# A change to a kernel

A Trainium2 kernel in Tile. Each change is traced through the code before it is run; then its result is given, and at the end why.

## The inputs

From the reference program:

~~~python
D_MODEL = 1024
BATCH = 1
SEQ = 128
DEPTH = 2
DEC_BATCH = 1
DEC_SEQ = 1024
PAST_LEN = 128
GRID_W = 64
HD = 64
SCALE = 1.0 / math.sqrt(HD)
BLK = 128
H_A = 8
KV_A = 2
G_A = H_A // KV_A
WINDOW = 128
D_A = H_A * HD
D_LRU = 512
LRU_BLOCKS = 8
LRU_BW = D_LRU // LRU_BLOCKS
CONV_W = 4
LRU_C = 8.0
H_C = 4
DV_C = 2 * HD
D_C = H_C * DV_C
N_BRANCH = 3
ROPE_BASE = 10000.0
ROPE_FREQS = HD // 4
EPS = 1e-6
SPLIT_SIZES = (D_A, KV_A * HD, KV_A * HD, D_A,
               D_LRU, D_LRU,
               H_C * 2 * HD, H_C * 2 * HD, D_C, D_C,
               N_BRANCH * D_MODEL)
IN_COLS = sum(SPLIT_SIZES)
kernel_name = "hybrid_dit_swa_rglru_diffattn_step"
~~~

The reference program's inputs, by name, type and shape:

~~~text
x_prompt: float32 [1, 128, 1024]
x_sample: float32 [1, 1024, 1024]
cache_a_k: float32 [1, 2, 128, 2, 64]
cache_a_v: float32 [1, 2, 128, 2, 64]
cache_c_k: float32 [1, 2, 128, 4, 2, 64]
cache_c_v: float32 [1, 2, 128, 4, 128]
state_lru: float32 [1, 2, 2, 512]
c: float32 [1, 1024]
c_ctx: float32 [1024]
norm_g: float32 [2, 1024]
mod_w: float32 [2, 1024, 3072]
mod_b: float32 [2, 3072]
w_in: float32 [2, 1024, 7424]
qn_a: float32 [2, 64]
kn_a: float32 [2, 64]
sink_a: float32 [2, 8]
conv_w: float32 [2, 4, 512]
conv_b: float32 [2, 512]
lru_wa: float32 [2, 2, 8, 64, 64]
lru_ba: float32 [2, 2, 512]
lru_wx: float32 [2, 2, 8, 64, 64]
lru_bx: float32 [2, 2, 512]
lru_lam: float32 [2, 2, 512]
qn_c: float32 [2, 64]
kn_c: float32 [2, 64]
lam_q1: float32 [2, 64]
lam_k1: float32 [2, 64]
lam_q2: float32 [2, 64]
lam_k2: float32 [2, 64]
subln_c: float32 [2, 128]
w_br_a: float32 [2, 512, 1024]
w_br_b: float32 [2, 512, 1024]
w_br_c: float32 [2, 512, 1024]
w_out: float32 [2, 1024, 1024]
~~~

## The kernel

This version passes the check below. Parts that the changes do not touch are left out, as marked.

~~~python
import math
from contextlib import ExitStack
import numpy as np
import concourse.bass as bass
import concourse.tile as tile
from concourse import mybir
from concourse._compat import with_exitstack
F32 = mybir.dt.float32
F32R = mybir.dt.float32r
I32 = mybir.dt.int32
AF = mybir.ActivationFunctionType
ALU = mybir.AluOpType
AX = mybir.AxisListType
DM = 1024
DEPTH = 2
NTOK = 1152
NT = 9
KT = 8
EPS = 1e-6
NEG = -1.0e30
HPO = 2000
TPO = 1500
MPO = 0
MPW = -1000
MPP = 1600
LPO = 2500
MLAG = 1
LAG2 = (7, 8)
MODN = (10, 13, 16, 19)
LRUN = (0, 2, 4, 5)
STO = 12
MODW = ((0, 1), (0, 4), (0, 7), (1, 1), (1, 4), (1, 7), (2, 1), (2, 4))
WUK = 1
XPOS = 1
XT = 'EDT'
XT3 = 'ET'
BGQ = (2, 2, 2, 3, 2, 1)
BG0 = (6, 2, 2, 1, 1, 0)
BGA = (3, 2, 2, 2, 2, 2)
RINGS = {"S": 26, "P": 7, "T": 2, "Q": 2, "W": 7, "D": 3, "E": 2, "cx": 1, "tab": 1}
CQA, CKA, CVA, CGA, CXB, CGB, CQC, CKC, CVC, CGC, CMG = (
    0, 512, 640, 768, 1280, 1792, 2304, 2816, 3328, 3840, 4352)
R_NG, R_MB, R_CW, R_CB, R_BA, R_BX, R_LM, R_ST, R_SL = 0, 8, 32, 48, 52, 60, 68, 76, 84
@with_exitstack
def hybrid_dit_kernel(ctx, tc, I, O):
    nc = tc.nc
    PSUM = bass.MemoryType.PSUM
    big = ctx.enter_context(tc.tile_pool(name="big", bufs=1))
    psp = ctx.enter_context(tc.tile_pool(name="ps", bufs=1, space=PSUM))
    drp = ctx.enter_context(tc.tile_pool(name="dr", bufs=1, space=bass.MemoryType.DRAM))
    PSB = {"s": 4, "t": 3, "o": 1}
    def ps(tag, *shape):
        return psp.tile([128] + list(shape), F32, tag=tag, name="ps_" + tag, bufs=PSB[tag])
    def tl(tag, *shape, bufs=1):
        return big.tile([128] + list(shape), F32, tag=tag, name=tag, bufs=bufs)
    def al(tag, name, *shape):
        return big.tile([128] + list(shape), F32, tag=tag, name=name, bufs=RINGS[tag])
    def r(ap):
        return ap.bitcast(F32R)
    def bc(ap, axis, n):
        sl = [slice(None)] * axis + [None]
        ap = ap[tuple(sl)]
        shp = list(ap.shape)
        shp[axis] = n
        return ap.to_broadcast(shp)
    V, A, Pq, T = nc.vector, nc.scalar, nc.gpsimd, nc.tensor
    def dma(out, in_):
        nc.sync.dma_start(out=out, in_=in_)
    def acopy(out, in_, scale=1.0):
        A.activation(out=out, in_=in_, func=AF.Copy, scale=scale)
    def tt(e, out, a, b, op):
        e.tensor_tensor(out=out, in0=a, in1=b, op=op)
    def ts(e, out, a, s1, op0, s2=None, op1=None):
        if op1 is None:
            e.tensor_scalar(out=out, in0=a, scalar1=s1, scalar2=None, op0=op0)
        else:
            e.tensor_scalar(out=out, in0=a, scalar1=s1, scalar2=s2, op0=op0, op1=op1)
    def stt(out, a, s, b, op0, op1):
        V.scalar_tensor_tensor(out=out, in0=a, scalar=s, in1=b, op0=op0, op1=op1)
    ident = tl("ident", 128)
    one = tl("one", 1)
    xres = drp.tile([NT, 128, DM], F32, name="xres")
    osp = [drp.tile([4, 128, NTOK], F32, name=f"osp{b}") for b in range(3)]
    xsp, gsp = (drp.tile([4, 128, NTOK], F32, name=n) for n in ("xsp", "gsp"))
    V.memset(one, 1.0)
    def rsqrt(x, n, scale, eps=None):
# ... lines 87 to 95 left out
        for _ in range(3):
# ... lines 97 to 99 left out
        return y
    def split(hi, lo, raw, eh="A", el="P"):
        if eh == "A":
            acopy(r(hi), raw)
        else:
            V.tensor_copy(r(hi), raw)
        tt(Pq if el == "P" else V, r(lo), raw, hi, ALU.subtract)
    def ws_load(wcols, kt):
        raw = al("W", "wsraw", kt, 128)
        wcols(raw)
        hi, lo = al("W", "wsh", kt, 128), al("W", "wsl", kt, 128)
        split(hi, lo, raw)
        return hi, lo
    def w_in_cols(l, c0):
        def f(lo):
            dma(lo, I["w_in"][l, :, c0:c0 + 128].rearrange("(k p) n -> p k n", p=128))
        return f
    def mm3(out, lh, ll, rh, rl, first, last):
        T.matmul(out=out, lhsT=r(lh), rhs=r(rh), start=first, stop=False)
        T.matmul(out=out, lhsT=r(lh), rhs=r(rl), start=False, stop=False)
        T.matmul(out=out, lhsT=r(ll), rhs=r(rh), start=False, stop=last)
    class Lay:
        pass
    def hchunk(L, c, k):
        return L.hh[k][:, 3 * c:3 * c + 3, :], L.hl[k][:, 3 * c:3 * c + 3, :]
    def ws_chunk(L, hi, lo, c):
        p = ps("s", 384)
        for k in range(KT):
            a, b = hchunk(L, c, k)
            mm3(p, hi[:, k, :], lo[:, k, :], a, b, k == 0, k == KT - 1)
        return p
    def ws_gemm(L, wcols, consume):
        hi, lo = ws_load(wcols, KT)
        for c in range(3):
            consume(c, ws_chunk(L, hi, lo, c))
    def layer_vectors(l):
        D = Ls[l].D = Lay()
# ... lines 137 to 159 left out
    def layer_scalars(D):
# ... lines 161 to 170 left out
        V.tensor_reduce(out=lamc[:, 0:2], in_=pr, axis=AX.X, op=ALU.add)
# ... lines 172 to 184 left out
        t0, t1, t2, t3 = (lnt[:, i, :] for i in range(4))
# ... lines 186 to 192 left out
        NS = 9
        ts(V, t3, t2, 1.0 / (2 * NS + 1), ALU.mult, 1.0 / (2 * NS - 1), ALU.add)
        for n in range(NS - 2, -1, -1):
            tt(V, t3, t3, t2, ALU.mult)
            ts(V, t3, t3, 1.0 / (2 * n + 1), ALU.add)
        tt(V, t3, t3, t1, ALU.mult)
        ts(V, t3, t3, 2.0, ALU.mult)
        ts(V, t0, lm, -1.0, ALU.mult, 0.0, ALU.max)
# ... lines 201 to 203 left out
    def silu_c():
# ... lines 205 to 207 left out
        dma(rows[8:16, :], I["c_ctx"].rearrange("(k n) -> k n", n=128))
        p = ps("t", 128)
        T.transpose(p, rows, ident)
        cv, th, sc = tl("cv", 2, 8), tl("thc", 2, 8), tl("sc", 8, 2)
        V.tensor_copy(cv.rearrange("p s k -> p (s k)"), p[:, 0:16])
# ... lines 213 to 215 left out
        return sc
    def mod_rows(D, b0, n):
        pr = ps("s", 128 * n)[0:2, :]
        for k0 in range(0, KT, 2):
            w = al("S", "modw", 2, 128 * n)
            dma(w, I["mod_w"][D.l, k0 * 128:(k0 + 2) * 128, b0 * 128:(b0 + n) * 128].rearrange("(k p) n -> p k n", p=128))
            for k in (k0, k0 + 1):
                T.matmul(out=pr, lhsT=sc[:, k, :], rhs=w[:, k - k0, :], start=(k == 0), stop=(k == KT - 1))
            if k < KT - 1:
                yield
        row = al("D", "mrow", 128 * n)[0:2, :]
        acopy(row, pr)
        p = ps("t", n, 2)
        for b in range(n):
            T.transpose(p[:, b, :], row[:, 128 * b:128 * b + 128], ident[0:2, 0:2])
        for s in range(2):
            tt(V, D.modt[:, b0:b0 + n, s], p[:, :, s], D.cols[:, R_MB + b0:R_MB + b0 + n], ALU.add)
        yield
    def mod_chunk(D, b0, n, tag):
        acc = al(tag, "macc", 2, 128 * n)
        m = 3 if tag == "S" else 2
        for k0 in range(0, KT, m):
            k1 = min(k0 + m, KT)
            w = al(tag, "modw", k1 - k0, 128 * n)
            dma(w, I["mod_w"][D.l, k0 * 128:k1 * 128, b0 * 128:(b0 + n) * 128].rearrange("(k p) n -> p k n", p=128))
            for k in range(k0, k1):
                for s in range(2):
                    c = sc[:, k, s:s + 1]
                    if k == 0:
                        ts(V, acc[:, s, :], w[:, k - k0, :], c, ALU.mult)
                    else:
                        stt(acc[:, s, :], w[:, k - k0, :], c, acc[:, s, :], ALU.mult, ALU.add)
        with tc.high_priority(offset=MPP):
            p = ps("t", n, 2)
            for b in range(n):
                for s in range(2):
                    T.matmul(out=p[:, b, s:s + 1], lhsT=acc[:, s, b * 128:(b + 1) * 128], rhs=one,
                             start=True, stop=True)
            for s in range(2):
                tt(V, D.modt[:, b0:b0 + n, s], p[:, :, s], D.cols[:, R_MB + b0:R_MB + b0 + n], ALU.add)
    def mod_gs(D, k0, k1):
        for s in range(2):
            stt(D.gs[:, s, k0:k1], D.modt[:, 8 + k0:8 + k1, s], 1.0, D.cols[:, R_NG + k0:R_NG + k1],
                ALU.add, ALU.mult)
    def alloc_h(L):
        hs = [al("S", "h", 9, 128) for _ in range(2 * KT)]
        L.hh, L.hl = hs[0::2], hs[1::2]
    def to_h(L, c, k, xn, tags):
        D = L.D
        p = ps(tags[k % len(tags)], 3, 128)
        for t in range(3):
            T.transpose(p[:, t, :], xn(t, k), ident)
        for (t0, t1, s) in (((0, 1, 1), (1, 3, 0)) if c == 0 else ((0, 3, 0),)):
            if k % 4 == 3:
                ts(V, p[:, t0:t1, :], p[:, t0:t1, :], D.gs[:, s, k:k + 1], ALU.mult, D.modt[:, k, s:s + 1], ALU.add)
            else:
                A.activation(out=p[:, t0:t1, :], in_=p[:, t0:t1, :], func=AF.Identity,
                             scale=D.gs[:, s, k:k + 1], bias=D.modt[:, k, s:s + 1])
        a, b = hchunk(L, c, k)
        split(a, b, p, "A", "V")
    def load_unit_consts(L):
        l = L.l
        tab = tl("tab", 20, 64)
        L.cos, L.sin, L.gain = tab[:, 0:8], tab[:, 8:16], tab[:, 16:20]
        dma(L.cos, I["ropecos"].rearrange("(i p) n -> p i n", p=128))
        dma(L.sin, I["ropesin"].rearrange("(i p) n -> p i n", p=128))
        for i, nm in enumerate(("qn_c", "kn_c", "qn_a", "kn_a")):
            dma(L.gain[:, i, :], I[nm][l:l + 1, :].to_broadcast([128, 64]))
    def load_wu(L, groups, early=False):
        src = I["w_in"][L.l].rearrange("(k p) n -> p k n", p=128)
        raws, w = [], []
        def conv(raw):
            m = raw.shape[1]
            hi, lo = al("W", "uwh", m, 384), al("W", "uwl", m, 384)
            split(hi, lo, raw, "A", "P")
            return [(hi[:, j, :], lo[:, j, :]) for j in range(m)]
        for k0 in (0, 3, 6):
            m = min(3, KT - k0)
            raw = al("W", "wuraw", m, 384)
            for g, c0 in enumerate(groups):
                dma(raw[:, :, 128 * g:128 * g + 128], src[:, k0:k0 + m, c0:c0 + 128])
            raws.append(raw)
            if not early:
                w += conv(raws.pop())
        for raw in raws:
            w += conv(raw)
        return w
    def tok_gemm(L, i, w):
        p = ps("s", 384)
        for k in range(KT):
            mm3(p, L.hh[k][:, i, :], L.hl[k][:, i, :], w[k][0], w[k][1], k == 0, k == KT - 1)
        return p
    def qk_rows(L, i0, pss, gains, dsts, eng=None):
        Pe = eng or Pq
        nt, nh = len(pss), 2 * len(gains)
        raw, tmp = al("D", "qkraw", nt, nh, 64), al("D", "qktmp", nt, nh, 64)
        rs = tl("qkss", 12, bufs=2)[:, 0:nt * nh]
        f2 = lambda ap: ap.rearrange("p t h d -> p (t h) d")
        for t in range(nt):
            acopy(raw[:, t, :, :], pss[t][:, 0:64 * nh].rearrange("p (h d) -> p h d", d=64))
        A.activation(out=tmp, in_=raw, func=AF.Square)
        V.tensor_reduce(out=rs, in_=f2(tmp), axis=AX.X, op=ALU.add)
        y = rsqrt(rs, nt * nh, 1.0 / 64)
        tt(V, f2(raw), f2(raw), bc(y, 2, 64), ALU.mult)
        g0 = 0
        while g0 < len(gains):
            g1 = g0
            while g1 < len(gains) and gains[g1] == gains[g0]:
                g1 += 1
            hs = slice(2 * g0, 2 * g1)
            g = L.gain[:, gains[g0], :][:, None, None, :].to_broadcast([128, nt, 2 * (g1 - g0), 64])
            tt(Pe, raw[:, :, hs, :], raw[:, :, hs, :], g, ALU.mult)
            g0 = g1
        t0 = 1 if i0 == 0 else 0
        n = nt - t0
        b0 = i0 + t0 - 1
        ra = raw.rearrange("p t h (a s f) -> p t h a s f", a=2, s=2)
        ta = tmp.rearrange("p t h (a s f) -> p t h a s f", a=2, s=2)
        sa = L.sin.rearrange("p i (a s f) -> p i a s f", a=2, s=2)
        for t in range(t0, nt):
            for s in range(2):
                sinb = sa[:, i0 + t - 1, None, :, s, :].to_broadcast([128, nh, 2, 16])
                tt(Pe, ta[:, t, :, :, s, :], ra[:, t, :, :, 1 - s, :], sinb, ALU.mult)
        cosb = L.cos[:, b0:b0 + n, None, :].to_broadcast([128, n, nh, 64])
        tt(Pe, raw[:, t0:nt, :, :], raw[:, t0:nt, :, :], cosb, ALU.mult)
        for g, dst in enumerate(dsts):
            hs = slice(2 * g, 2 * g + 2)
            if dst is None:
                dst = raw[:, :, hs, :]
            elif t0:
                Pe.tensor_copy(dst[:, 0, :, :], raw[:, 0, hs, :])
            tt(Pe, dst[:, t0:nt, :, :], raw[:, t0:nt, hs, :], tmp[:, t0:nt, hs, :], ALU.add)
        return raw
    def put_k(d0, d1, p):
        lo, up = slice(0, 64), slice(64, 128)
        acopy(r(d0[lo]), p[lo])
        acopy(r(d1[up]), p[up])
        tt(V, r(d0[up]), p[lo], d0[lo], ALU.subtract)
        tt(V, r(d1[lo]), p[up], d1[up], ALU.subtract)
    def q_conv(src, nb):
        e = al("E", "qdup", nb, 2, 64)
        V.tensor_copy(e[:, :, 0, :], src)
        acopy(e[:, :, 1, :], src)
        q = al("Q", "qhl", 2, nb, 128)
        p = ps("t", nb, 128)
        for b in range(nb):
            T.transpose(p[:, b, :], e[:, b, :, :].rearrange("p s d -> p (s d)"), ident)
        acopy(r(q[:, 0]), p)
        tt(V, r(q[:, 1]), p, q[:, 0], ALU.subtract)
        return q
    def gate_silu(L, c0, put):
        gate = al("S", "gate", NTOK)
        def f(c, p):
            t = al("D", "gt", 384)
            A.activation(out=t, in_=p, func=AF.Tanh, scale=0.5)
            stt(gate[:, c * 384:(c + 1) * 384], t, 1.0, p, ALU.add, ALU.mult)
        hi, lo = ws_load(w_in_cols(L.l, c0), KT)
        put(gate)
        for c in range(3):
            f(c, ws_chunk(L, hi, lo, c))
            yield
    class Unit:
        pass
    def c_groups(h):
        return [CQC + 128 * h, CKC + 128 * h, CVC + 128 * h]
    def qkv_gemm(L, u, w, gains, okey, oval, eng=None):
        u.q, u.kr, u.vr = al("S", "uq", 9, 2, 64), al("S", "ukr", 9, 2, 64), al("S", "uvr", 9, 128)
        for i0 in range(0, 9, 3):
            pss = []
            for t in range(3):
                p = tok_gemm(L, i0 + t, w)
                acopy(u.vr[:, i0 + t, :], p[:, 256:384])
                pss.append(p)
                if t < 2:
                    yield
            ii = slice(i0, i0 + 3)
            qk_rows(L, i0, pss, gains, [u.q[:, ii, :, :], u.kr[:, ii, :, :]], eng)
            if i0 == 0:
                dma(okey, u.kr[:, 0, :, :])
                dma(oval, u.vr[:, 0, :])
            yield
    def k_conv(u, cache, kdst):
        kc = al("E", "kc", 128)
        dma(kc, cache)
        kt = lambda i: u.kr[:, i, :, :].rearrange("p h d -> p (h d)")
        for c in range(3):
            p = ps("t", 3, 128)
            for t in range(3):
                b = 3 * c + t
                T.transpose(p[:, t, :], kt(b + 1) if b < 8 else kc, ident)
            for d0, d1, s, n in kdst(3 * c, 3):
                put_k(d0, d1, p[:, s:s + n, :])
        p = ps("t", 128)
        T.transpose(p, kt(0), ident)
        u.x = al("cx", "xkv", 4, 128)
        u.xk = [u.x[:, 0], u.x[:, 1]]
        put_k(u.xk[0], u.xk[1], p)
    def v_conv(u, cache, pair=False):
        u.xv = [u.x[:, 2], u.x[:, 3]]
        u.v = [al("S", "uv", 9, 128) for _ in range(2)]
        vc = al("E", "vc", 128)
        dma(vc, cache)
        for dst, src in (([v[:, 0:8, :] for v in u.v], u.vr[:, 1:9, :]),
                         ([v[:, None, :] for v in u.xv], u.vr[:, 0:1, :]),
                         ([v[:, 8:9, :] for v in u.v], vc[:, None, :])):
            if pair:
                for m in range(2):
                    split(dst[m][:, :, 0:64], dst[m][:, :, 64:128], src[:, :, 64 * m:64 * m + 64], "V", "P")
            else:
                split(dst[0], dst[1], src, "V", "P")
    def c_kconv(L, u, h):
        u.k = [al("S", "ck", 9, 128) for _ in range(2)]
        k_conv(u, I["cache_c_k"][0, L.l, :, h, :, :].rearrange("t m d -> t (m d)"),
               lambda b0, n: [(u.k[0][:, b0:b0 + n, :], u.k[1][:, b0:b0 + n, :], 0, n)])
    def c_probs(L, u, i, q, t):
        sm = tl("csm", 16, bufs=3)
        mx = sm[:, 0:6].rearrange("p (a b) -> p a b", a=2)
        m, nm = sm[:, 6:8], sm[:, 8:10]
        l1, al_ = sm[:, 10:11], sm[:, 11:12]
        Ss = []
        for mp in range(2):
            S = al("P", "P", 1152)
            Ss.append(S)
            qh, ql = r(q[:, 0, 2 * t + mp, :]), r(q[:, 1, 2 * t + mp, :])
            for c in range(3 if i else 1):
                n = 384 if i else 128
                kk = r(u.k[mp][:, 3 * c:3 * c + 3, :] if i else u.xk[mp])
                p = ps("s", n)
                T.matmul(out=p, lhsT=qh, rhs=kk, start=True, stop=False)
                T.matmul(out=p, lhsT=ql, rhs=kk, start=False, stop=True)
                V.tensor_scalar(out=S[:, n * c:n * c + n], in0=p, scalar1=1.0, scalar2=NEG,
                                op0=ALU.mult, op1=ALU.max, accum_out=mx[:, mp, c:c + 1])
        n = 1152 if i else 128
        if i:
            V.tensor_reduce(out=m, in_=mx, axis=AX.X, op=ALU.max)
            ts(V, nm, m, -0.125, ALU.mult)
        else:
            ts(V, nm, mx[:, :, 0], -0.125, ALU.mult)
        l0 = u.l0[:, i:i + 1]
        for mp, acc in ((1, l1), (0, l0)):
            A.activation(out=Ss[mp][:, 0:n], in_=Ss[mp][:, 0:n], func=AF.Exp, scale=0.125,
                         bias=nm[:, mp:mp + 1], accum_out=acc)
        V.reciprocal(al_, l1)
        stt(al_, l0, L.D.lamc[:, 3:4], al_, ALU.mult, ALU.mult)
        stt(Ss[0][:, 0:n], Ss[1][:, 0:n], al_, Ss[0][:, 0:n], ALU.mult, ALU.add)
        return Ss[0]
    def c_pv(L, u, tiles, Ps):
        w = 128 * len(tiles)
        nb = 1 if tiles[0] == 0 else 9
        po = ps("o", w)
        for b0 in range(0, nb, 2):
            n = min(2, nb - b0)
            p = ps("t", n, w)
            for b in range(n):
                for j, Pm in enumerate(Ps):
                    T.transpose(p[:, b, j * 128:(j + 1) * 128], Pm[:, (b0 + b) * 128:(b0 + b + 1) * 128], ident)
            pt = al("T", "PT", 2, n, w)
            th, tlo = pt[:, 0], pt[:, 1]
            acopy(r(th), p)
            tt(V, r(tlo), p, th, ALU.subtract)
            for b in range(n):
                kb = b0 + b
                vh, vl = u.xv if nb == 1 else (u.v[0][:, kb, :], u.v[1][:, kb, :])
                mm3(po, vh, vl, th[:, b, :], tlo[:, b, :], kb == 0, kb == nb - 1)
        acopy(u.o[:, tiles[0] * 128:tiles[0] * 128 + w], po)
    def c_finish(L, u, h):
        sq = al("T", "sq", 1152)
        A.activation(out=sq, in_=u.o, func=AF.Square)
        p = ps("t", 9)
        for i in range(9):
            T.matmul(out=p[:, i:i + 1], lhsT=sq[:, i * 128:(i + 1) * 128], rhs=one, start=True, stop=True)
        e2 = tl("e2", 9)
        stt(e2, u.l0, EPS, u.l0, ALU.mult, ALU.mult)
        y = rsqrt(p, 9, 1.0 / 128, e2)
        for c in range(3):
            pb = ps("t", 3, 128)
            for t in range(3):
                i = 3 * c + t
                T.matmul(out=pb[:, t, :], lhsT=y[:, i:i + 1].to_broadcast([128, 128]), rhs=ident, start=True, stop=True)
            oc = u.o[:, c * 384:(c + 1) * 384].rearrange("p (t n) -> p t n", t=3)
            stt(oc, oc, L.D.sub1, pb, ALU.mult, ALU.mult)
            tt(Pq, u.o[:, c * 384:(c + 1) * 384], u.o[:, c * 384:(c + 1) * 384],
               u.gate[:, c * 384:(c + 1) * 384], ALU.mult)
        dma(osp[2][h], u.o)
    KROW = ((0, 1, 8, 2, 3, 8, 4, 5, 6), (5, 6, 7, 8))
    WIN = ((0, 0, 3, 2), (0, 0, 4, 0), (0, 1, 4, 0), (0, 3, 4, 0),
           (0, 4, 4, 0), (0, 5, 4, 4), (1, 0, 4, 5), (1, 1, 3, 0))
    def a_kconv(L):
        l, u = L.l, L.ua
        t1 = [al("S", "ak", 9, 128) for _ in range(2)]
        t2 = al("S", "ak2", 2, 4, 128)
        u.k = [(t1[kv], t2[:, kv]) for kv in range(2)]
        def kdst(b0, n):
            out = []
            for row in range(2):
                pos = 0
                while pos < len(KROW[row]):
                    b = KROW[row][pos]
                    if not b0 <= b < b0 + n:
                        pos += 1
                        continue
                    m = 1
                    while b + m < b0 + n and KROW[row][pos + m:pos + m + 1] == (b + m,):
                        m += 1
                    out.append((u.k[0][row][:, pos:pos + m, :], u.k[1][row][:, pos:pos + m, :], b - b0, m))
                    pos += m
            return out
        k_conv(u, I["cache_a_k"][0, l].rearrange("t m d -> t (m d)"), kdst)
    def a_gemm2(L):
        u, w = L.ua, L.wu2
        u.qs = [u.q] + [al("S", "aq", 9, 2, 64) for _ in range(3)]
        for i0 in range(0, 9, 2):
            n = min(2, 9 - i0)
            pss = []
            for t in range(n):
                pss.append(tok_gemm(L, i0 + t, w))
                if t < n - 1:
                    yield
            qk_rows(L, i0, pss, (2, 2, 2), [u.qs[g][:, i0:i0 + n, :, :] for g in (1, 2, 3)])
            yield
    def a_probs(L, g, tiles, q):
        u = L.ua
        kv, nt = g // 2, len(tiles)
        sm = tl("asm", 5, 4, bufs=3)
        mx, nm, ls, es, rc = (sm[:, j, 0:2 * nt] for j in range(5))
        Ps = []
        for t, i in enumerate(tiles):
            nb, m0 = 1, None
            if i:
                row, k0, nb, m0 = WIN[i - 1]
            n = nb * 128
            S2 = al("P", "PA", 2, 512)
            for j in range(2):
                b = 2 * t + j
                S = S2[:, j, 0:n]
                Ps.append(S)
                p = ps("s", n)
                kk = r(u.k[kv][row][:, k0:k0 + nb, :] if i else u.xk[kv])
                T.matmul(out=p, lhsT=r(q[:, 0, b, :]), rhs=kk, start=True, stop=False)
                T.matmul(out=p, lhsT=r(q[:, 1, b, :]), rhs=kk, start=False, stop=True)
                if m0 is None:
                    V.tensor_scalar(out=S, in0=p, scalar1=1.0, scalar2=NEG, op0=ALU.mult, op1=ALU.max,
                                    accum_out=mx[:, b:b + 1])
                else:
                    V.tensor_tensor_reduce(out=S, in0=p, in1=L.mask[:, m0:m0 + nb, :].rearrange("p a b -> p (a b)"),
                                           op0=ALU.add, op1=ALU.max, scale=1.0, scalar=NEG, accum_out=mx[:, b:b + 1])
        two = lambda ap: ap[:, 2 * g:2 * g + 2][:, None, :].to_broadcast([128, nt, 2])
        tj = lambda ap: ap.rearrange("p (t j) -> p t j", j=2)
        tt(V, tj(mx), tj(mx), two(L.D.sink8), ALU.max)
        ts(V, nm, mx, -0.125, ALU.mult)
        tt(V, tj(es), tj(nm), two(L.D.sink), ALU.add)
        A.activation(out=es, in_=es, func=AF.Exp)
        for b, S in enumerate(Ps):
            A.activation(out=S, in_=S, func=AF.Exp, scale=0.125, bias=nm[:, b:b + 1], accum_out=ls[:, b:b + 1])
        tt(V, ls, ls, es, ALU.add)
        V.reciprocal(rc, ls)
        for b, S in enumerate(Ps):
            if b < 2:
                acopy(S, S, scale=rc[:, b:b + 1])
            else:
                ts(V, S, S, rc[:, b:b + 1], ALU.mult)
        return Ps
    def a_pv(L, g, tiles, Ps, Oa):
        u = L.ua
        kv, nt = g // 2, len(tiles)
        po = ps("o", nt, 2, 128)
        for t, i in enumerate(tiles):
            if i == 0:
                vs = [u.xv[kv]]
            else:
                row, k0, nb, m0 = WIN[i - 1]
                vs = [u.v[kv][:, b, :] for b in KROW[row][k0:k0 + nb]]
            for b0 in range(0, len(vs), 2):
                n = min(2, len(vs) - b0)
                p = ps("t", n, 256)
                for b in range(n):
                    for j in range(2):
                        T.transpose(p[:, b, 128 * j:128 * j + 128],
                                    Ps[2 * t + j][:, (b0 + b) * 128:(b0 + b + 1) * 128], ident)
                pt = al("T", "PT", 2, n, 256)
                th, tlo = pt[:, 0], pt[:, 1]
                acopy(r(th), p)
                tt(V, r(tlo), p, th, ALU.subtract)
                for b in range(n):
                    kb = b0 + b
                    for k, x in enumerate((th, tlo)):
                        T.matmul(out=po[:, t, :, :], lhsT=r(vs[kb]), rhs=r(x[:, b, :]), start=kb + k == 0,
                                 stop=k == 1 and kb == len(vs) - 1)
        i = tiles[0]
        for j in range(2):
            h0, h1 = slice(64 * j, 64 * j + 64), slice(64 - 64 * j, 128 - 64 * j)
            oj = Oa[h0, i * 128:(i + nt) * 128].rearrange("p (t n) -> p t n", t=nt)
            acopy(oj, po[h1, :, j, :], scale=0.5)
            stt(oj, po[h0, :, j, :], 0.5, oj, ALU.mult, ALU.add)
    def a_finish(L, g, Oa):
        for c in range(3):
            s = slice(384 * c, 384 * c + 384)
            tt(Pq, Oa[:, s], Oa[:, s], L.gates[g][:, s], ALU.mult)
        dma(osp[0][g], Oa)
    GR = ((0,), (1, 2), (3, 4), (5, 6), (7, 8))
    def unit_phase(L):
# ... lines 617 to 620 left out
        def flush():
            nonlocal pend, done
            d, done = done, None
            if pend:
                pend()
                pend = None
            if d:
                d()
        def start(h):
            u = Unit()
            if h < 4:
                L.units.append(u)
                return qkv_gemm(L, u, L.wu, (0, 1), O["nck"][0, l, :, h, :, :], O["ncv"][0, l, :, h, :],
                                V if h == 0 else None)
            L.ua = u
            return qkv_gemm(L, u, L.wu, (2, 3), O["nak"][0, l], O["nav"][0, l].rearrange("t v d -> t (v d)"))
        def background():
            for h in range(4):
                L.wu = load_wu(L, c_groups(h + 1) if h < 3 else a_groups)
                yield from start(h + 1)
                yield from gate_silu(L, CGC + 128 * h, lambda gate, u=L.units[h]: setattr(u, "gate", gate))
            L.wu2 = load_wu(L, [CQA + 128, CQA + 256, CQA + 384])
            yield from a_gemm2(L)
            for g in range(4):
                yield from gate_silu(L, CGA + 128 * g, L.gates.append)
                if g:
                    yield from lru_x(L, g - 1)
            yield from lru_x(L, 3)
        def step(n):
            for _ in range(n):
                next(bg, None)
        def fg(f, *args):
            with tc.high_priority(offset=HPO):
                return f(*args)
        for _ in start(0):
            pass
        bg = background()
        step(BG0[0])
        fg(c_kconv, L, L.units[0], 0)
        for h in range(4):
            u = L.units[h]
            u.l0 = tl("l0", 9, bufs=2)
            qn = BGQ if h else BG0
            if h:
                step(qn[0])
            fg(v_conv, u, I["cache_c_v"][0, l, :, h, :])
            for g, tiles in enumerate(GR):
                n = len(tiles)
                q = fg(q_conv, u.q[:, tiles[0]:tiles[0] + n, :, :].rearrange("p t m d -> p (t m) d"), 2 * n)
                Ps = [fg(c_probs, L, u, tiles[0], q, 0)]
                fg(flush)
                if n == 2:
                    Ps.append(fg(c_probs, L, u, tiles[1], q, 1))
                def pend(u=u, tiles=tiles, Ps=Ps, h=h, g=g):
                    if g == 0:
                        u.o = al("P", "O", 1152)
                    c_pv(L, u, tiles, Ps)
                    if g == 4:
                        nonlocal done
                        done = lambda: c_finish(L, u, h)
                step(qn[g + 1])
            if h < 3:
                fg(c_kconv, L, L.units[h + 1], h + 1)
            else:
                fg(a_kconv, L)
        u = L.ua
        fg(v_conv, u, I["cache_a_v"][0, l].rearrange("t v d -> t (v d)"), True)
        fg(flush)
        L.mask = al("P", "mask", 9, 128)
        dma(L.mask, I["mask"].rearrange("p (a b) -> p a b", a=9))
        step(BGA[0])
        for g in range(4):
            for n, tiles in enumerate(GR):
                i, m = tiles[0], len(tiles)
                q = fg(q_conv, (u.qs[g] if g else u.q)[:, i:i + m, :, :].rearrange("p t h d -> p (t h) d"), 2 * m)
                Ps = fg(a_probs, L, g, tiles, q)
                fg(flush)
                def pend(g=g, n=n, tiles=tiles, Ps=Ps):
                    if n == 0:
                        L.Oa = al("P", "Oa", 1152)
                    a_pv(L, g, tiles, Ps, L.Oa)
                    if n == 4:
                        nonlocal done
                        done = lambda o=L.Oa: a_finish(L, g, o)
                step(BGA[n + 1])
        fg(flush)
        fg(flush)
        for _ in bg:
            pass
    def lru_x(L, ct):
        def fx(c, p):
            t = al("D", "xt", 384)
            acopy(t, p)
            dma(xsp[ct][:, 384 * c:384 * c + 384], t)
        def fg(c, p):
            d = al("D", "gxt", 2, 384)
            t, g = d[:, 0], d[:, 1]
            A.activation(out=t, in_=p, func=AF.Tanh, scale=0.5)
            stt(g, t, 1.0, p, ALU.add, ALU.mult)
            dma(gsp[ct][:, 384 * c:384 * c + 384], g)
        for f, c0 in ((fx, CXB), (fg, CGB)):
            hi, lo = ws_load(w_in_cols(L.l, c0 + 128 * ct), KT)
            for c in range(3):
                f(c, ws_chunk(L, hi, lo, c))
                yield
    def lru(L, ct):
# ... lines 727 to 733 left out
        V.memset(wr, 0.0)
        for k, nm in enumerate(("lru_wa", "lru_wx")):
            for b in range(2):
                s = slice(64 * b, 64 * b + 64)
                dma(wr[s, 2 * k:2 * k + 2, s], I[nm][l, :, 2 * ct + b, :, :].rearrange("d c e -> c d e"))
        split(wh, wl, wr)
        cw = lambda j: cols[:, R_CW + 4 * j + ct:R_CW + 4 * j + ct + 1]
        u = al("T", "lu", NTOK)
        ts(V, u, x, cw(2), ALU.mult, cols[:, R_CB + ct:R_CB + ct + 1], ALU.add)
        for j in (0, 1, 3):
            for (a0, a1) in ((0, 128), (128, NTOK)):
                t0, t1 = (a0, a1 - 1) if j == 3 else (a0 + 2 - j, a1)
                stt(u[:, t0:t1], x[:, t0 + j - 2:t1 + j - 2], cw(j), u[:, t0:t1], ALU.mult, ALU.add)
        ra = [al("P", "lr", NTOK) for _ in range(2)]
        ri = [al("P", "li", NTOK), al("S", "li", NTOK)]
        for c in range(3):
            s = slice(384 * c, 384 * c + 384)
            uhl = al("D", "luhl", 2, 384)
            split(uhl[:, 0, :], uhl[:, 1, :], u[:, s])
            for d in range(2):
                for k, (dst, hb) in enumerate(((ra, D.hba), (ri, D.hbx))):
                    p = ps("t", 384)
                    m = 2 * k + d
                    mm3(p, wh[:, m, :], wl[:, m, :], uhl[:, 0, :], uhl[:, 1, :], True, True)
                    A.activation(out=dst[d][:, s], in_=p, func=AF.Tanh, scale=0.5,
                                 bias=hb[:, 4 * d + ct:4 * d + ct + 1])
                stt(ri[d][:, s], ri[d][:, s], 1.0, u[:, s], ALU.add, ALU.mult)
        av = []
        for d in range(2):
            kc, nk = D.kcol[:, 4 * d + ct:4 * d + ct + 1], D.nkcol[:, 4 * d + ct:4 * d + ct + 1]
            a = al("T", "la", NTOK)
            av.append(a)
            A.activation(out=a, in_=ra[d], func=AF.Exp, scale=nk, bias=nk)
            A.activation(out=ra[d], in_=ra[d], func=AF.Tanh, scale=kc, bias=kc)
        for d in range(2):
            for c in range(2):
                s = slice(576 * c, 576 * c + 576)
                t = al("D", "lt2", 576)
                A.activation(out=t, in_=av[d][:, s], func=AF.Square)
# ... lines 773 to 775 left out
        for d in range(2):
# ... lines 777 to 779 left out
            for (a0, a1, ini) in ((0, 128, 0.0), (128, NTOK, st)):
                if d == 0:
                    s = slice(a0, a1)
                else:
                    s = slice(a1 - 1, a0 - 1 if a0 else None, -1)
                V.tensor_tensor_scan(out=ra[d][:, s], data0=a[:, s], data1=ri[d][:, s], initial=ini,
                                     op0=ALU.mult, op1=ALU.add)
# ... lines 787 to 790 left out
        for c in range(3):
            s = slice(384 * c, 384 * c + 384)
            g = al("D", "lg", 384)
            dma(g, gsp[ct][:, s])
            stt(res[:, s], res[:, s], 0.5, g, ALU.mult, ALU.mult)
        dma(osp[1][ct], res)
    def state_out(L):
        p = ps("t", 128)
        T.transpose(p[0:8, :], L.D.fin, ident)
        so = al("D", "so", 128)
        V.tensor_copy(so[0:8, :], p[0:8, :])
        dma(O["nst"][0, L.l].rearrange("d (k n) -> (d k) n", n=128), so[0:8, :])
    OTAG = {2: "SSSSSSSS", 0: "PPTTSSSS", 1: "SSSSSSSS"}
    def load_o(L, br):
        out = []
        for k in range(4):
            hi, lo = al(OTAG[br][2 * k], "oh", NTOK), al(OTAG[br][2 * k + 1], "ol", NTOK)
            out.append((hi, lo))
            dma(lo, osp[br][k])
            acopy(r(hi), lo)
            tt(V if k % 2 else Pq, r(lo), lo, hi, ALU.subtract)
        return out
    def wbr_cols(l, br, j):
        nm = ("w_br_a", "w_br_b", "w_br_c")[br]
        cs = slice(j * 128, (j + 1) * 128)
        def f(lo):
            dma(lo, I[nm][l, :, cs].rearrange("(k p) n -> p k n", p=128))
        return f
    YTAG = ["P", "P", "P", "P", "S", "Q", "Q", "tab"]
    def tail_merge(L, br, j, c, mw, m):
        p = ws_chunk(L, mw[0], mw[1], c)
        A.activation(out=m, in_=p, func=AF.Tanh, scale=0.5)
    def tail_branch(L, order, j, c, ohl, wb, m):
        p2 = ps("s", 384)
        cs = slice(c * 384, (c + 1) * 384)
        for k in range(4):
            mm3(p2, wb[:, 0, k, :], wb[:, 1, k, :], ohl[k][0][:, cs], ohl[k][1][:, cs], k == 0, k == 3)
        yj = L.yr[j][:, cs]
        if order == 0:
            stt(yj, m, 1.0, p2, ALU.add, ALU.mult)
        else:
            stt(p2, m, 1.0, p2, ALU.add, ALU.mult)
            tt(V, yj, yj, p2, ALU.add)
    def wbr_load(L, br, j):
        raw = al("W", "wbraw", 4, 128)
        wbr_cols(L.l, br, j)(raw)
        wb = al("W", "wb", 2, 4, 128)
        split(wb[:, 0], wb[:, 1], raw)
        return wb
    MTAG = ("E", "E", "cx")
    def tail_step(L, br, order, j, o, lag):
        mw = ws_load(w_in_cols(L.l, CMG + 1024 * br + 128 * j), KT)
        wb = wbr_load(L, br, j)
        if order == 0:
            L.yr.append(al(YTAG[j], "yr", NTOK))
        for c in range(3):
            m = al(MTAG[c], "mg", 384)
            tail_merge(L, br, j, c, mw, m)
            def branch(c=c, m=m):
                tail_branch(L, order, j, c, o[br], wb, m)
# ... lines 851 to 853 left out
    def y_split(L, j, c):
        if c == 0:
            th, tlo = {5: "SP", 6: "PP", 7: "QQ"}.get(j, "SS")
            L.y.append((al(th, "yh", NTOK), al(tlo, "yl", NTOK)))
        yh, yl = L.y[j]
        s = slice(384 * c, 384 * c + 384)
        split(yh[:, s], yl[:, s], L.yr[j][:, s], "A", "P" if (j + c) % 3 == 0 and j < 6 else "V")
# ... lines 861 to 875 left out
    def gate_rows(D, q4, dst):
        for s in range(2):
            p = ps("t", 2, 128)
            for k in range(2):
                T.matmul(out=p[:, k, :], lhsT=D.modt[:, 16 + 2 * q4 + k, s:s + 1].to_broadcast([128, 128]),
                         rhs=ident, start=True, stop=True)
            acopy(dst[:, s, :], p.rearrange("p k n -> p (k n)"), scale=0.5)
    def x_in(l, i):
        if l:
            return xres[i]
        return I["x_prompt"][0] if i == 0 else I["x_sample"][0, (i - 1) * 128:i * 128, :]
    def load_wo(L, q4, tag):
        w = []
        for k0 in (0, 4):
            raw = al("W", "woraw", 4, 256)
            dma(raw, I["w_out"][L.l, k0 * 128:(k0 + 4) * 128, q4 * 256:(q4 + 1) * 256]
                .rearrange("(k p) n -> p k n", p=128))
            hi, lo = al(tag, "woh", 4, 256), al(tag, "wol", 4, 256)
            split(hi, lo, raw, "V", "P")
            w += [(hi[:, j, :], lo[:, j, :]) for j in range(4)]
        return w
# ... lines 897 to 956 left out
                        def xn(t, k, xas=xas, xl=xl):
                            if k < 6:
                                return xas[t][:, k * 128:(k + 1) * 128]
                            return xl[:, t, (k - 6) * 128:(k - 5) * 128]
# ... lines 961 to 963 left out
    for l in range(DEPTH):
        L = Lay()
# ... lines 966 to 968 left out
    def drive(*gens):
        for g in gens:
            next(g, None)
    L = Ls[0]
# ... lines 973 to 977 left out
    def load_x(i):
        xs[i] = al("S", "x0", 1024)
        dma(xs[i], x_in(0, i))
    xq = al("T", "xsq", 1024)
    def norm_x(c):
        ss = tl("ssq0", 4, bufs=3)
        for t in range(3):
            A.activation(out=xq, in_=xs[3 * c + t], func=AF.Square, accum_out=ss[:, t:t + 1])
        y = rsqrt(ss[:, 0:3], 3, 1.0 / DM)
        for t in range(3):
            ts(V, xs[3 * c + t], xs[3 * c + t], y[:, t:t + 1], ALU.mult)
    for n, b0 in enumerate((0, 8, 4, 12)):
        g = mod_rows(L.D, b0, 4)
        for _ in range(3):
            drive(vec, g)
        for _ in vec:
# ... lines 994 to 1013 left out
    for l in range(DEPTH):
        L = Ls[l]
# ... lines 1016 to 1050 left out
_INS = ['x_prompt', 'x_sample', 'cache_a_k', 'cache_a_v', 'cache_c_k', 'cache_c_v', 'state_lru',
# ... lines 1052 to 1054 left out
_OUTS = [('yp', (1, 128, 1024)), ('ys', (1, 1024, 1024)), ('nak', (1, 2, 128, 2, 64)), ('nav', (1, 2, 128, 2, 64)),
         ('nck', (1, 2, 128, 4, 2, 64)), ('ncv', (1, 2, 128, 4, 128)), ('nst', (1, 2, 2, 512))]
def _consts():
    f = np.float32
    T = 1024
    row = np.repeat(np.arange(T // 64), 64).astype(f)
    col = np.tile(np.arange(64), T // 64).astype(f)
# ... lines 1062 to 1073 left out
def kernel(**inputs):
# ... lines 1075 to 1077 left out
    arrays, I, Od = {}, {}, {}
    src = {n: np.ascontiguousarray(inputs[n]) for n in _INS}
    src.update(_consts())
    for name, a in src.items():
        arrays[f"in_{name}_dram"] = a
        I[name] = nc.dram_tensor(f"in_{name}_dram", a.shape, mybir.dt.from_np(a.dtype), kind="ExternalInput").ap()
    for i, (name, shape) in enumerate(_OUTS):
        Od[name] = nc.dram_tensor(f"out_{i}_dram", shape, F32, kind="ExternalOutput").ap()
# ... lines 1086 to 1090 left out
~~~

## The check

Each version is built for the chip and then run in the instruction-level simulator with its race detector on. The run must end, and the outputs must be finite and agree with the reference within bounds. A version can fail by a data race, a semaphore race, a deadlock, NaN or inf, wrong values, a read of memory that it has not written, or a refusal by the build. The simulator fills memory that was never written with NaN and refuses most reads of bytes that still belong to an earlier tile. Tile gives a tile its slot at its first write; tiles of one tag take their slots in the order in which the code first writes them, while other ready work may be reordered; a deadlock over slots is found when the kernel is built.

## Change 1, to the kernel above

~~~diff
--- before.py
+++ after.py
@@ -346,23 +346,22 @@
                 Pe.tensor_copy(dst[:, 0, :, :], raw[:, 0, hs, :])
             tt(Pe, dst[:, t0:nt, :, :], raw[:, t0:nt, hs, :], tmp[:, t0:nt, hs, :], ALU.add)
         return raw
-    def put_k(d0, d1, p):
-        lo, up = slice(0, 64), slice(64, 128)
-        acopy(r(d0[lo]), p[lo])
-        acopy(r(d1[up]), p[up])
-        tt(V, r(d0[up]), p[lo], d0[lo], ALU.subtract)
-        tt(V, r(d1[lo]), p[up], d1[up], ALU.subtract)
-    def q_conv(src, nb):
-        e = al("E", "qdup", nb, 2, 64)
-        V.tensor_copy(e[:, :, 0, :], src)
-        acopy(e[:, :, 1, :], src)
-        q = al("Q", "qhl", 2, nb, 128)
-        p = ps("t", nb, 128)
-        for b in range(nb):
-            T.transpose(p[:, b, :], e[:, b, :, :].rearrange("p s d -> p (s d)"), ident)
+    def put_k(hi, lo, p):
+        acopy(r(hi), p)
+        tt(V, r(lo), p, hi, ALU.subtract)
+    def q_conv(src, nt):
+        q = al("E", "qhl", 2, nt, 128)
+        p = ps("t", nt, 128)
+        for b in range(nt):
+            T.transpose(p[:, b, :], src[:, b, :, :].rearrange("p s d -> p (s d)"), ident)
         acopy(r(q[:, 0]), p)
         tt(V, r(q[:, 1]), p, q[:, 0], ALU.subtract)
         return q
+    HALF = (slice(0, 64), slice(64, 128))
+    def qk_pair(pp, q, t, kh, kl):
+        for n, (qi, k) in enumerate(((0, kh), (0, kl), (1, kh))):
+            for hf, out in zip(HALF, pp):
+                T.matmul(out=out, lhsT=r(q[hf, qi, t, :]), rhs=r(k[hf]), start=n == 0, stop=n == 2)
     def gate_silu(L, c0, put):
         gate = al("S", "gate", NTOK)
         def f(c, p):
@@ -394,24 +393,15 @@
                 dma(okey, u.kr[:, 0, :, :])
                 dma(oval, u.vr[:, 0, :])
             yield
-    def k_conv(u, cache, kdst):
+    def k_conv(u, cache, runs, put):
         kc = al("E", "kc", 128)
         dma(kc, cache)
-        kt = lambda i: u.kr[:, i, :, :].rearrange("p h d -> p (h d)")
-        for c in range(3):
-            p = ps("t", 3, 128)
-            for t in range(3):
-                b = 3 * c + t
-                T.transpose(p[:, t, :], kt(b + 1) if b < 8 else kc, ident)
-            for d0, d1, s, n in kdst(3 * c, 3):
-                put_k(d0, d1, p[:, s:s + n, :])
-        p = ps("t", 128)
-        T.transpose(p, kt(0), ident)
-        u.x = al("cx", "xkv", 4, 128)
-        u.xk = [u.x[:, 0], u.x[:, 1]]
-        put_k(u.xk[0], u.xk[1], p)
+        for n, blocks in enumerate(runs):
+            p = ps("t", len(blocks), 128)
+            for t, b in enumerate(blocks):
+                T.transpose(p[:, t, :], kc if b == 8 else u.kr[:, (b + 1) % 10, :, :].rearrange("p h d -> p (h d)"), ident)
+            put(n, p)
     def v_conv(u, cache, pair=False):
-        u.xv = [u.x[:, 2], u.x[:, 3]]
         u.v = [al("S", "uv", 9, 128) for _ in range(2)]
         vc = al("E", "vc", 128)
         dma(vc, cache)
@@ -425,25 +415,26 @@
                 split(dst[0], dst[1], src, "V", "P")
     def c_kconv(L, u, h):
         u.k = [al("S", "ck", 9, 128) for _ in range(2)]
+        x = al("cx", "xkv", 5, 128)
+        u.xk, u.xv = (x[:, 0], x[:, 1]), (x[:, 2], x[:, 3])
+        def put(n, p):
+            hi, lo = [k[:, 3 * n:3 * n + 3, :] for k in u.k] if n < 3 else [k[:, None, :] for k in u.xk]
+            put_k(hi, lo, p)
         k_conv(u, I["cache_c_k"][0, L.l, :, h, :, :].rearrange("t m d -> t (m d)"),
-               lambda b0, n: [(u.k[0][:, b0:b0 + n, :], u.k[1][:, b0:b0 + n, :], 0, n)])
+               ((0, 1, 2), (3, 4, 5), (6, 7, 8), (9,)), put)
     def c_probs(L, u, i, q, t):
         sm = tl("csm", 16, bufs=3)
         mx = sm[:, 0:6].rearrange("p (a b) -> p a b", a=2)
         m, nm = sm[:, 6:8], sm[:, 8:10]
         l1, al_ = sm[:, 10:11], sm[:, 11:12]
-        Ss = []
-        for mp in range(2):
-            S = al("P", "P", 1152)
-            Ss.append(S)
-            qh, ql = r(q[:, 0, 2 * t + mp, :]), r(q[:, 1, 2 * t + mp, :])
-            for c in range(3 if i else 1):
-                n = 384 if i else 128
-                kk = r(u.k[mp][:, 3 * c:3 * c + 3, :] if i else u.xk[mp])
-                p = ps("s", n)
-                T.matmul(out=p, lhsT=qh, rhs=kk, start=True, stop=False)
-                T.matmul(out=p, lhsT=ql, rhs=kk, start=False, stop=True)
-                V.tensor_scalar(out=S[:, n * c:n * c + n], in0=p, scalar1=1.0, scalar2=NEG,
+        Ss = [al("P", "P", 1152) for _ in range(2)]
+        for c in range(3 if i else 1):
+            n = 384 if i else 128
+            kh, kl = (u.k[0][:, 3 * c:3 * c + 3, :], u.k[1][:, 3 * c:3 * c + 3, :]) if i else u.xk
+            pp = [ps("s", n) for _ in range(2)]
+            qk_pair(pp, q, t, kh, kl)
+            for mp in range(2):
+                V.tensor_scalar(out=Ss[mp][:, n * c:n * c + n], in0=pp[mp], scalar1=1.0, scalar2=NEG,
                                 op0=ALU.mult, op1=ALU.max, accum_out=mx[:, mp, c:c + 1])
         n = 1152 if i else 128
         if i:
@@ -497,30 +488,29 @@
             tt(Pq, u.o[:, c * 384:(c + 1) * 384], u.o[:, c * 384:(c + 1) * 384],
                u.gate[:, c * 384:(c + 1) * 384], ALU.mult)
         dma(osp[2][h], u.o)
-    KROW = ((0, 1, 8, 2, 3, 8, 4, 5, 6), (5, 6, 7, 8))
-    WIN = ((0, 0, 3, 2), (0, 0, 4, 0), (0, 1, 4, 0), (0, 3, 4, 0),
-           (0, 4, 4, 0), (0, 5, 4, 4), (1, 0, 4, 5), (1, 1, 3, 0))
+    KROW = ((0, 1, 8, 2, 3, 8, 4, 5, 6), (7, 8))
+    WIN = ((((0, 0, 3),), 2), (((0, 0, 4),), 0), (((0, 1, 4),), 0), (((0, 3, 4),), 0),
+           (((0, 4, 4),), 0), (((0, 5, 4),), 4), (((0, 7, 2), (1, 0, 2)), 5), (((0, 8, 1), (1, 0, 2)), 0))
     def a_kconv(L):
         l, u = L.l, L.ua
-        t1 = [al("S", "ak", 9, 128) for _ in range(2)]
-        t2 = al("S", "ak2", 2, 4, 128)
-        u.k = [(t1[kv], t2[:, kv]) for kv in range(2)]
-        def kdst(b0, n):
-            out = []
-            for row in range(2):
-                pos = 0
-                while pos < len(KROW[row]):
-                    b = KROW[row][pos]
-                    if not b0 <= b < b0 + n:
-                        pos += 1
-                        continue
-                    m = 1
-                    while b + m < b0 + n and KROW[row][pos + m:pos + m + 1] == (b + m,):
-                        m += 1
-                    out.append((u.k[0][row][:, pos:pos + m, :], u.k[1][row][:, pos:pos + m, :], b - b0, m))
-                    pos += m
-            return out
-        k_conv(u, I["cache_a_k"][0, l].rearrange("t m d -> t (m d)"), kdst)
+        t1 = [[al(tag, "ak", 9, 128) for _ in range(2)] for tag in "QS"]
+        t2 = al("S", "ak2", 9, 128)
+        x = al("cx", "xkv", 5, 128)
+        u.k = [(t1[kv], [t2[:, 4 * kv + 2 * j:4 * kv + 2 * j + 2, :] for j in range(2)]) for kv in range(2)]
+        u.xk = [(x[:, 2 * kv], x[:, 2 * kv + 1]) for kv in range(2)]
+        u.xv = [x[:, 4], t2[:, 8]]
+        def put(n, p):
+            for kv in range(2):
+                if n < 3:
+                    hi, lo = [k[:, 3 * n:3 * n + 3, :] for k in u.k[kv][0]]
+                else:
+                    hi, lo = u.k[kv][1] if n == 3 else [k[:, None, :] for k in u.xk[kv]]
+                for hf in HALF:
+                    acopy(r(hi[hf]), p[HALF[kv]])
+                for hf in HALF:
+                    tt(V, r(lo[hf]), p[HALF[kv]], hi[HALF[kv]], ALU.subtract)
+        k_conv(u, I["cache_a_k"][0, l].rearrange("t m d -> t (m d)"),
+               [KROW[0][3 * n:3 * n + 3] for n in range(3)] + [KROW[1], (9,)], put)
     def a_gemm2(L):
         u, w = L.ua, L.wu2
         u.qs = [u.q] + [al("S", "aq", 9, 2, 64) for _ in range(3)]
@@ -540,19 +530,20 @@
         mx, nm, ls, es, rc = (sm[:, j, 0:2 * nt] for j in range(5))
         Ps = []
         for t, i in enumerate(tiles):
-            nb, m0 = 1, None
-            if i:
-                row, k0, nb, m0 = WIN[i - 1]
+            win, m0 = WIN[i - 1] if i else (None, None)
+            nb = sum(w[2] for w in win) if i else 1
             n = nb * 128
             S2 = al("P", "PA", 2, 512)
-            for j in range(2):
+            pp = [ps("s", n) for _ in range(2)]
+            o = 0
+            for row, k0, m in win or ((0, 0, 1),):
+                kh, kl = [x[:, k0:k0 + m, :] for x in u.k[kv][row]] if i else u.xk[kv]
+                qk_pair([p[:, o:o + 128 * m] for p in pp], q, t, kh, kl)
+                o += 128 * m
+            for j, p in enumerate(pp):
                 b = 2 * t + j
                 S = S2[:, j, 0:n]
                 Ps.append(S)
-                p = ps("s", n)
-                kk = r(u.k[kv][row][:, k0:k0 + nb, :] if i else u.xk[kv])
-                T.matmul(out=p, lhsT=r(q[:, 0, b, :]), rhs=kk, start=True, stop=False)
-                T.matmul(out=p, lhsT=r(q[:, 1, b, :]), rhs=kk, start=False, stop=True)
                 if m0 is None:
                     V.tensor_scalar(out=S, in0=p, scalar1=1.0, scalar2=NEG, op0=ALU.mult, op1=ALU.max,
                                     accum_out=mx[:, b:b + 1])
@@ -583,8 +574,7 @@
             if i == 0:
                 vs = [u.xv[kv]]
             else:
-                row, k0, nb, m0 = WIN[i - 1]
-                vs = [u.v[kv][:, b, :] for b in KROW[row][k0:k0 + nb]]
+                vs = [u.v[kv][:, b, :] for row, k0, m in WIN[i - 1][0] for b in KROW[row][k0:k0 + m]]
             for b0 in range(0, len(vs), 2):
                 n = min(2, len(vs) - b0)
                 p = ps("t", n, 256)
@@ -666,7 +656,7 @@
             fg(v_conv, u, I["cache_c_v"][0, l, :, h, :])
             for g, tiles in enumerate(GR):
                 n = len(tiles)
-                q = fg(q_conv, u.q[:, tiles[0]:tiles[0] + n, :, :].rearrange("p t m d -> p (t m) d"), 2 * n)
+                q = fg(q_conv, u.q[:, tiles[0]:tiles[0] + n, :, :], n)
                 Ps = [fg(c_probs, L, u, tiles[0], q, 0)]
                 fg(flush)
                 if n == 2:
@@ -692,7 +682,7 @@
         for g in range(4):
             for n, tiles in enumerate(GR):
                 i, m = tiles[0], len(tiles)
-                q = fg(q_conv, (u.qs[g] if g else u.q)[:, i:i + m, :, :].rearrange("p t h d -> p (t h) d"), 2 * m)
+                q = fg(q_conv, (u.qs[g] if g else u.q)[:, i:i + m, :, :], m)
                 Ps = fg(a_probs, L, g, tiles, q)
                 fg(flush)
                 def pend(g=g, n=n, tiles=tiles, Ps=Ps):
~~~

### Trace

1. Hunks in order.
   - `put_k` and `q_conv`: K becomes a hi tile and a lo tile. `qdup` goes, and `qhl` moves from tag Q to tag E. New `HALF` and `qk_pair` use 64-partition operands.
   - `k_conv`: loops over `runs` with a `put` callback; block 9 means kr row 0.
   - `c_kconv`: `xkv` grows from 4 to 5 blocks on tag cx and sets `u.xk` and `u.xv`.
   - `c_probs`: two "s" PSUM tiles at once.
   - `KROW`/`WIN`: windows become lists of segments.
   - `a_kconv`: two `ak` on Q, two on S, and `ak2` of 9 blocks on S.
   - `a_probs`, `a_pv`: segment loops. The two callers pass [n, 2, 64] slices.

2. Indexing in `k_conv`. `u.kr[:, (b + 1) % 10, :, :]` has 9 rows. b=0 gives row 1, b=7 gives row 8, b=8 takes `kc`, and b=9 gives 10 % 10 = 0, the prompt row. No index reaches 9. For C the runs are (0,1,2), (3,4,5), (6,7,8), (9,). `put` at n=0 fills blocks 0:3, at n=2 blocks 6:9 with the cache at 8, and at n=3 fills `k[:, None, :]` from p of [128,1,128]. Shapes agree, and `c_pv` also has the cache at 8 in `u.v`.

3. Does the C product mean the same? `q_conv` transposes (s d), so rows 0-63 hold map 0 and rows 64-127 map 1. K is transposed from (h d) the same way. `qk_pair` forms qh·kh, qh·kl and ql·kh per half, with start at n=0 and stop at n=2. Only ql·kl is dropped, the same omission as `mm3`. Values are kept to the same order.

4. Legality of half-height matmuls. Both operands start at partition 0, or both at 64, K=64, output from partition 0. The Trainium skill's TensorE page allows row positions 0/32/64/96 taken from where both operands start. Two row tiles may run concurrently; the PSUM page warns that different row tiles must not write one bank at once. Here `pp` holds two separate tiles, each padded to a bank, and half 0 always writes `pp[0]`, half 1 always `pp[1]`. A later user of either bank waits for the VectorE read that releases the slot. That suspicion ends at `pp = [ps("s", n) for _ in range(2)]`.

5. Two segments in one bank, tile i=7: segment (0,7,2) fills columns 0:256 with a complete group, then (1,0,2) starts at column 256 with start=True. By the PSUM page that clears bits, not data, and the first group is already complete. Matmuls finish in program order. Columns 0:256 survive.

6. Window contents. `KROW[0]` is 0,1,8,2,3,8,4,5,6. i=1: 0,1,8. i=4: positions 3..6 = 2,3,8,4. i=6: 8,4,5,6. i=7: positions 7,8 = 5,6, then 7,8; formerly 5,6,7,8. i=8: position 8 = 6, then 7,8; formerly 6,7,8. Mask starts 2,0,0,0,0,4,5,0 and nb 3,4,4,4,4,4,4,3 are unchanged. `a_pv` walks the same segments, so V matches the probability columns. i=0: `win` is None, the default (0,0,1) uses `u.xk[kv]`, `m0` is None, nb=1.

7. `a_kconv` writes. Runs: (0,1,8), (2,3,8), (4,5,6), (7,8), (9,). n<3 fills `ak` 0:9. n=3 fills `t2` 0:2 and 2:4 for kv=0, 4:6 and 6:8 for kv=1. n=4 fills x[0..3]. `u.xv` is x[4] and t2[8], written in `v_conv` before any `a_pv`. No two pieces overlap, and every block read is written. In C, x[4] is never written and never read.

8. Are halves filled correctly? For kv=1, p[64:128] goes to hi[0:64] and hi[64:128]; lo subtracts `hi[HALF[kv]]`, the same start partition as p. Inputs share partitions, and only one input is PSUM. A moved output start of 64 already appears in the old `put_k` and in `acopy(oj, po[h1...])`, which the passing version ran. Both query heads of group g see kv = g//2. All operands of the `qk_pair` matmuls are written through `r(...)`.

9. PSUM "s", four slots: can the pair deadlock against the background? `qkv_gemm` keeps `pss` open across yields: after t=0 one tile, after t=1 two; after t=2 it runs `qk_rows` without a yield. Foreground now opens two. Worst case 2+2 = 4, exactly the ring. For c=1 the slots come back after the two `V.tensor_scalar` of c=0, already emitted. `a_gemm2` holds at most one across a yield; `ws_chunk` results are consumed before the yield. The count never reaches five.

10. Tag E, two slots. `qhl` now lives through both `c_probs` and a flush. Flushed code uses T, P and D; the printed background uses W, S, D and PSUM. `kc` and `vc` are taken when all readers of earlier `qhl` are already in the code. `kc` is read inside `k_conv`. Size 2·2·128 floats equals the old `qdup` maximum. No cycle.

11. Tag Q. The two `ak` tiles live from `a_kconv` until g=1 ends. In the printed lines the next Q writers are `yr` for j=5,6 in the tail, and `yh`/`yl` for j=7; the slot size 1152 floats is already set by `yr`. S keeps three tiles in `a_kconv`, as before. cx, one slot: the old x is last read by tile 0's `c_pv`, flushed well before the next `c_kconv` writes. Left-out lines of `unit_phase` could take Q or E; that is not visible.

12. Space: cx rises from 2048 to 2560 bytes. Visible ring sums: S 26·4608 = 119808, P and W 32256 each, T and Q 9216 each, D 3·3072 = 9216, E at least 4096, cx 2560, tab 5120: 223744 of the 229376 active bytes, the DMA scratch not yet taken off. `ident` is 512; the small printed tiles add about 1.1 KiB. Vectors in `layer_vectors`, `rsqrt` temporaries and the x tiles of `w_out_phase` are left out, so the total cannot be formed. The margin is narrow and remains the open risk. A fifth block in x with the sixth parked in `t2[:, 8]` keeps the growth at 512 bytes.

13. Weighing. No index, window, bank or slot fault was met. The riskiest new access is the pair of concurrent row tiles in `qk_pair`, closed by `pp = [ps("s", n) for _ in range(2)]` together with the four-slot count in step 9. The remaining doubt is 512 bytes of SBUF, whose failure would be a build refusal. The forecast is that the version will pass.

Verdict before the run: it passes the check (chance of passing: 80 in 100).

### Result

The version passed the check.

## Why change 1 passed

A near version read memory that it had not written, or went out of bounds:

~~~text
RuntimeError: Attempt to read data for sbuf tensor ak_5568 (id: 486) accessed memory that's potentially conflicting with
  - gate_4134 (line 57, id: 369)
~~~

From that version to this one:

~~~diff
--- before.py
+++ after.py
@@ -508,4 +508,5 @@
                 for hf in HALF:
                     acopy(r(hi[hf]), p[HALF[kv]])
+                for hf in HALF:
                     tt(V, r(lo[hf]), p[HALF[kv]], hi[HALF[kv]], ALU.subtract)
         k_conv(u, I["cache_a_k"][0, l].rearrange("t m d -> t (m d)"),
~~~

The place where the near version broke is `put` in `a_kconv`. Each half of `lo` is formed as `p[HALF[kv]]` minus `hi[HALF[kv]]`, so both halves of `lo` read one fixed half of `hi`. For kv=1 that half is partitions 64-127, which the loop `acopy(r(hi[hf]), p[HALF[kv]])` writes only on its second trip.

The near version had one loop for copy and subtract. On its first trip with kv=1 it wrote hi[0:64], then subtracted using hi[64:128], not yet written in that `ak` tile. The slot still held a `gate` tile's bytes. The message names exactly this pair, `ak_5568` against `gate_4134`. It fits kv=1: `for tag in "QS"` puts kv=0 on Q and kv=1 on S, and `gate` is an S tile. For kv=0 the half read is 0-63, written first, so the fused loop was harmless there.

The added second `for hf in HALF:` makes both copies precede both subtractions in the code, and Tile orders the read after the write it now finds. The rule, most reads of bytes that still belong to an earlier tile are refused, comes from the check; the order comes from the code.

In `qk_pair` the two row tiles write different PSUM tiles, so the PSUM page's warning on row tiles in one bank is met.

The trace in hindsight. The forecast was right. Step 8 came nearest: it noted that `lo` subtracts `hi[HALF[kv]]`, but checked partitions and legality, not that for kv=1 the half read is written second. The deciding order was therefore never tested. 

Steps 11 and 12 rested on left-out lines for the Q and E users and for the SBUF total; the pass settles the space and slot doubts for the build. In step 10, tag D in the flushed code is not in printed lines; they show T and P. The row-tile reasoning of step 4 was not run on a chip.

To carry over. When a hi/lo split fills two partition halves from one source half, check for each value of the index that the half being subtracted is written before the first subtraction.
